# A change to a kernel

A Trainium2 kernel in Tile. Each change is traced through the code before it is run; then its result is given, and at the end why.

## The inputs

From the reference program:

~~~python
D_MODEL = 1024
BATCH = 1
SEQ = 512
DEPTH = 2
CHUNK = 64
Q_BLOCK = 128
ROPE_THETA = 10000.0
NORM_EPS = 1e-6
F32 = jnp.float32
SSM_HEAD_DIM = 64
SSM_HEADS = D_MODEL // SSM_HEAD_DIM
SSM_INNER = SSM_HEADS * SSM_HEAD_DIM
SSM_STATE = 128
SSM_GROUPS = 2
CONV_WIDTH = 4
SSM_CONV_CH = SSM_INNER + 2 * SSM_GROUPS * SSM_STATE
DIFF_HEAD_DIM = 64
DIFF_HEADS = D_MODEL // (2 * DIFF_HEAD_DIM)
DIFF_WIDTH = DIFF_HEADS * 2 * DIFF_HEAD_DIM
EVEN_SIZES = (SSM_INNER, SSM_CONV_CH, SSM_HEADS, DIFF_WIDTH, DIFF_WIDTH, DIFF_WIDTH)
EVEN_IN = SSM_INNER + SSM_CONV_CH + SSM_HEADS + 3 * DIFF_WIDTH
EVEN_MIX = SSM_INNER + DIFF_WIDTH
S5_WIDTH = D_MODEL // 2
S5_GROUP = 16
S5_GROUPS = S5_WIDTH // S5_GROUP
S5_STATE = 64
MLA_HEADS = 8
MLA_NOPE = 64
MLA_ROPE = 32
MLA_V = 64
MLA_Q_RANK = 384
MLA_KV_RANK = 256
MLA_WIDTH = MLA_HEADS * MLA_V
ODD_SIZES = (S5_WIDTH, MLA_Q_RANK, MLA_KV_RANK, MLA_ROPE)
ODD_IN = S5_WIDTH + MLA_Q_RANK + MLA_KV_RANK + MLA_ROPE
~~~

The reference program's inputs, by name, type and shape:

~~~text
x: float32 [1, 512, 1024]
positions: int32 [1, 512]
norm_mix: float32 [2, 1024]
ev_w_in: float32 [1, 1024, 5648]
ev_conv_w: float32 [1, 4, 1536]
ev_conv_b: float32 [1, 1536]
ev_dt_bias: float32 [1, 16]
ev_a_log: float32 [1, 16]
ev_d_skip: float32 [1, 16]
ev_gate_norm: float32 [1, 1024]
ev_lambdas: float32 [1, 4, 64]
ev_subln: float32 [1, 128]
ev_w_out: float32 [1, 2048, 1024]
od_w_in: float32 [1, 1024, 1184]
od_lam_re: float32 [1, 32, 64]
od_lam_im: float32 [1, 32, 64]
od_log_step: float32 [1, 32]
od_b_re: float32 [1, 32, 64, 16]
od_b_im: float32 [1, 32, 64, 16]
od_c_re: float32 [1, 32, 16, 64]
od_c_im: float32 [1, 32, 16, 64]
od_d_skip: float32 [1, 512]
od_w_glu: float32 [1, 512, 512]
od_b_glu: float32 [1, 512]
od_q_norm: float32 [1, 384]
od_w_uq: float32 [1, 384, 768]
od_kv_norm: float32 [1, 256]
od_w_ukv: float32 [1, 256, 1024]
od_w_out: float32 [1, 1024, 1024]
norm_ffn: float32 [2, 1024]
ffn_gate: float32 [2, 1024, 2816]
ffn_up: float32 [2, 1024, 2816]
ffn_down: float32 [2, 2816, 1024]
norm_final: float32 [1024]
~~~

## The kernel

This version passes the check below. Parts that the changes do not touch are left out, as marked.

~~~python
import math
from contextlib import ExitStack
import numpy as np
import concourse.bass as bass
import concourse.tile as tile
from concourse import mybir
from concourse._compat import with_exitstack
F32 = mybir.dt.float32
F32R = mybir.dt.float32r
BF16 = mybir.dt.bfloat16
I32 = mybir.dt.int32
AF = mybir.ActivationFunctionType
# ... lines 13 to 15 left out
P = 128
T = 512
# ... lines 18 to 98 left out
def _bc(ap, shape, axis):
    return ap.unsqueeze(axis).broadcast_to(shape)
class Trunk:
# ... lines 102 to 107 left out
    def pool(self, ctx, name, bufs=1, space=None):
# ... lines 109 to 119 left out
    def ps(self, tag):
        return self.t(self.pp[tag], [P, T], tag)
# ... lines 122 to 125 left out
        raw = self.t(self.wraw, [P, 2048], "raw")
# ... lines 127 to 129 left out
    def wsplit(self, raw, o, nk, cw, keep=None):
# ... lines 131 to 204 left out
        held, self.held = self.held, None
        for evac, ps in held:
            evac(ps)
    def drive(self, items):
        us = [x for x in items if isinstance(x, dict)]
        nxt = {id(u): v for u, v in zip(us, us[1:])}
        seen = set()
        for u in us:
            if u["keep"] is None or u["keep"] not in seen:
                self.left[u["key"]] = self.left.get(u["key"], 0) + 1
            seen.add(u["keep"])
        self.order = list(self.left)
        self.prep(us[0])
        for x in items:
            if isinstance(x, dict):
                if id(x) in nxt:
                    self.prep(nxt[id(x)])
                self.fetch()
                self.compute(x)
            else:
                x()
        self.flush()
# ... lines 227 to 272 left out
    def rstd_tm(self, acc, n, tag="rs", pre=None, scale=1.0):
# ... lines 274 to 288 left out
    def rstd_row(self, rtm, dst=None):
        nc = self.nc
        ps = self.sm_tile()
        for b in range(4):
            nc.tensor.matmul(ps[:, b * P:(b + 1) * P], lhsT=rtm[:, b:b + 1].broadcast_to([P, P]), rhs=self.ident,
# ... lines 294 to 326 left out
    def setup(self):
# ... lines 328 to 330 left out
        pad = self.pool(ctx, "pad")
        self.hp = self.pool(ctx, "hp")
        self.xnp = self.pool(ctx, "xnp")
        self.tmp = self.pool(ctx, "tmp")
        self.wraw = self.pool(ctx, "wraw", 2)
        self.whl = self.pool(ctx, "whl", 2)
        nc.gpsimd.memset(self.t(pad, [P, PAD], "pad")[:, 0:1], 0.0)
        self.pp = {n: self.pool(ctx, "ps_" + n, b, PSUM) for n, b in (("mm", 2), ("sc", 2), ("tp", 2), ("po", 2))}
        self.n_unit = 0
        self.raws, self.kept, self.left = {}, {}, {}
        self.queue, self.held = [], None
        self.cst_sb = self.t(cp, [P, NCST], "cst")
        self.par_sb = self.t(cp, [P, NPAR], "par")
        nc.scalar.dma_start(out=self.par_sb, in_=self.a["par"])
        nc.scalar.dma_start(out=self.cst_sb, in_=self.a["cst"])
        self.ident = self.cst("ident")
        self.ones = self.t(cp, [P, P], "ones")
        nc.gpsimd.memset(self.ones, 1.0)
        self.mrow = self.t(cp, [1, P], "mrow", BF16)
        nc.gpsimd.memset(self.mrow[:, 0:64], 1.0)
        nc.gpsimd.memset(self.mrow[:, 64:128], 0.0)
        self.nrow = self.t(cp, [1, 64], "nrow", BF16)
        nc.gpsimd.memset(self.nrow, NEG)
        self.rowb = self.t(cp, [P, 32], "rowb")
        nc.scalar.dma_start(out=self.rowb, in_=self.a["rowp"].broadcast_to([P, 32]))
        self.sel = self.t(cp, [64, 16], "sel", F32R)
        nc.scalar.copy(out=self.sel, in_=self.cst("sel")[0:64, :])
        self.halfpi = self.t(cp, [P, 1], "hpi")
        nc.gpsimd.memset(self.halfpi, math.pi / 2)
        self.h = [self.t(self.hp, [P, T], f"h{i}") for i in range(KD)]
        self.xn = [None] * KD
        nc.sync.dma_start(out=self.h[0], in_=self.a["xt"][0:P, :])
    def load_x(self):
        nc = self.nc
        for i in range(KD):
            if i:
                nc.sync.dma_start(out=self.h[i], in_=self.a["xt"][i * P:(i + 1) * P, :])
            if i == 3:
                self.raws["bc0"] = self.wload("bc0")
        for i in range(KD):
            self.xn[i] = self.split_x(self.xnp, f"x{i}", self.h[i], self.par("nm0", i))
    def first_squares(self, sq):
        nc = self.nc
        for i in range(KD):
            nc.scalar.activation(out=sq[i], in_=self.h[i], func=AF.Square)
            if i % 2:
                nc.vector.tensor_tensor(out=sq[i], in0=sq[i], in1=sq[i - 1], op=ALU.add)
                if i > 1:
                    nc.vector.tensor_tensor(out=sq[i], in0=sq[i], in1=sq[i - 2], op=ALU.add)
        return {"acc": sq[KD - 1]}
    @staticmethod
    def run(gen):
        for _ in gen:
            pass
    def turns(self, f, ang, tmp, w=T, pool=False):
        v = self.nc.vector
        e = self.nc.gpsimd if pool else v
        hi, lo, g, r = tmp
        v.tensor_copy(out=hi, in_=ang)
        hf = hi.bitcast(F32)
        e.tensor_tensor(out=lo, in0=ang, in1=hf, op=ALU.subtract)
        for n, (src, c) in enumerate(((hf, INV2PI[0]), (lo, INV2PI[0]), (hf, INV2PI[1]))):
            yield
            v.tensor_scalar(out=g, in0=src, scalar1=c, scalar2=None, op0=ALU.mult)
            v.tensor_scalar(out=r, in0=g, scalar1=MAGIC, scalar2=MAGIC, op0=ALU.add, op1=ALU.subtract)
            if n == 0:
                e.tensor_tensor(out=f, in0=g, in1=r, op=ALU.subtract)
            else:
                e.tensor_tensor(out=g, in0=g, in1=r, op=ALU.subtract)
                e.tensor_tensor(out=f, in0=f, in1=g, op=ALU.add)
        yield
        v.scalar_tensor_tensor(out=f, in0=lo, scalar=INV2PI[1], in1=f, op0=ALU.mult, op1=ALU.add)
        v.scalar_tensor_tensor(out=f, in0=ang, scalar=INV2PI[2], in1=f, op0=ALU.mult, op1=ALU.add)
        self.wrap(f, r, pool)
    def wrap(self, f, r, pool=False):
        v = self.nc.vector
        e = self.nc.gpsimd if pool else v
        v.tensor_scalar(out=r, in0=f, scalar1=MAGIC, scalar2=MAGIC, op0=ALU.add, op1=ALU.subtract)
        e.tensor_tensor(out=f, in0=f, in1=r, op=ALU.subtract)
        v.tensor_scalar(out=f, in0=f, scalar1=-0.4999999, scalar2=0.4999999, op0=ALU.max, op1=ALU.min)
# ... lines 411 to 419 stand in the diff
        self.sincos(cos, cos, sin, sg, tmp[1])
    def sincos(self, f, cos, sin, sg, tmp):
        nc = self.nc
        nc.scalar.activation(out=sin, in_=f, func=AF.Sin, scale=sg)
        nc.scalar.activation(out=tmp, in_=f, func=AF.Abs)
        nc.scalar.activation(out=cos, in_=tmp, func=AF.Sin, bias=self.halfpi, scale=-2.0 * math.pi)
    def even(self, E):
        nc, a = self.nc, self.a
        V, A, G, PE = nc.vector, nc.scalar, nc.gpsimd, nc.tensor
        ident = self.ident
        xs8 = lambda: self.xn
        ctx = ExitStack()
        sp = ssp = None
        def t2(tag, dt=F32, bufs=None):
            return self.t(sp, [P, T], tag, dt, bufs)
        def sm(tag, w=64, dt=F32, bufs=None):
            return self.t(ssp, [P, w], "s_" + tag, dt, bufs)
        def start():
            nonlocal sp, ssp
            sp, ssp = self.pool(ctx, "ev"), self.pool(ctx, "evs")
            self.load_x()
            self.held = []
        def first_norm():
            E["st"] = self.first_squares([t2(x) for x in ("hs00", "hs01", "hs02", "hs10", "hs11", "hs12", "fx0",
                                                          "fx1")])
            E["mask"] = sm("mask", P)
            nc.sync.dma_start(out=E["mask"], in_=a["mask"])
            self.norm_done(E)
            self.rope = {n: self.t(self.cp, [P, T], "rope_" + n) for n in ("cos", "sin")}
            tq = [t2("qa0", F32R if i == 2 else F32, 2) for i in range(2)]
            tq += [t2("qa1", F32R if i == 0 else F32, 2) for i in range(2)] + [t2("eb1")]
            E["rope"] = self.rope_tables(self.rope["cos"], self.rope["sin"], self.cst("if64"), self.cst("sg64"), tq, True)
        def rope_step():
            next(E["rope"], None)
        def ropes():
            for n in ("cos", "sin"):
                V.tensor_tensor(out=self.rope[n], in0=self.rope[n], in1=E["rbc"], op=ALU.mult)
        def raw_tile():
            return self.t(ssp, [P, T + 4], "qraw", bufs=2)
        def lam():
            lp = sm("lp", 2)
            V.memset(lp, 0.0)
            lam4 = self.par("lam", 0, 4)
            V.tensor_tensor(out=lp[0:64, :], in0=lam4[0:64, 0:4:2], in1=lam4[0:64, 1:4:2], op=ALU.mult)
            psl = self.sm_tile()
            PE.matmul(psl[:, 0:2], lhsT=self.ones, rhs=lp, start=True, stop=True)
            le = sm("le", 2)
            A.activation(out=le, in_=psl[:, 0:2], func=AF.Exp)
            E["nlam"] = sm("nlam", 1)
            V.scalar_tensor_tensor(out=E["nlam"], in0=le[:, 1:2], scalar=-LAM_INIT, in1=le[:, 0:1], op0=ALU.add,
                                   op1=ALU.subtract)
        def ev_dt(_, ps):
            E["dt16"] = t2("eb0")[0:16, :]
            A.copy(out=E["dt16"], in_=ps[:16, :])
            self.later(1, steps1)
            self.later(5, steps2)
            self.later(6, steps3)
        def steps1():
            psd = self.sm_tile()
            for b in range(4):
                PE.transpose(psd[:, b * 16:(b + 1) * 16], E["dt16"][:, b * P:(b + 1) * P], ident[0:16, 0:16])
            xv = sm("xv")
            for b in range(4):
                V.scalar_tensor_tensor(out=xv[:, b * 16:(b + 1) * 16], in0=psd[:, b * 16:(b + 1) * 16],
                                       scalar=E["rtm"][:, b:b + 1], in1=self.rowb[:, 0:16], op0=ALU.mult,
                                       op1=ALU.add)
            e, w, z, z2, pl = (sm(n) for n in ("e", "w", "z", "z2", "pl"))
            V.scalar_tensor_tensor(out=w, in0=xv, scalar=-1.0, in1=xv, op0=ALU.mult, op1=ALU.min)
            A.activation(out=e, in_=w, func=AF.Exp)
            V.tensor_scalar(out=w, in0=e, scalar1=2.0, scalar2=None, op0=ALU.add)
            V.reciprocal(out=w, in_=w)
            V.tensor_tensor(out=z, in0=e, in1=w, op=ALU.mult)
            V.tensor_tensor(out=z2, in0=z, in1=z, op=ALU.mult)
            V.tensor_scalar(out=pl, in0=z2, scalar1=2.0 / 17, scalar2=2.0 / 15, op0=ALU.mult, op1=ALU.add)
            for c in (13, 11, 9, 7, 5, 3, 1):
                V.tensor_tensor(out=pl, in0=pl, in1=z2, op=ALU.mult)
                V.tensor_scalar(out=pl, in0=pl, scalar1=2.0 / c, scalar2=None, op0=ALU.add)
            V.tensor_tensor(out=pl, in0=pl, in1=z, op=ALU.mult)
            dtm = E["dtm"] = sm("dtm")
            V.scalar_tensor_tensor(out=dtm, in0=xv, scalar=0.0, in1=pl, op0=ALU.max, op1=ALU.add)
# ... lines 500 to 583 left out
        def head_decay(h, eb):
            ps = self.ps("sc")
            PE.matmul(ps, lhsT=self.sel[:, h:h + 1].broadcast_to([64, P]), rhs=E["acsr"], start=True, stop=True)
# ... lines 587 to 601 left out
        def pair_out(i, eb, ms):
# ... lines 603 to 607 left out
            for c in range(4):
                for hh in range(2):
                    co = ((2 * i + hh) % 8) * 64
                    PE.matmul(py[hh * 64:hh * 64 + 64, c * P:(c + 1) * P], lhsT=xdt[g][c][:, co:co + 64],
                              rhs=ms[hh][:, c * P:(c + 1) * P], start=True, stop=True)
# ... lines 613 to 640 left out
        W = {}
# ... lines 642 to 645 left out
                    ps = self.ps("mm" if p or half else "sc")
# ... lines 647 to 711 left out
        def scores(hd, qb):
            (qa, q2), (k1, k2) = qs[hd], ks[hd]
            if qb == 3:
                W["ss", hd] = sm("ss", 8, bufs=2)
            ss = W["ss", hd]
            n = (qb + 1) * P
            qsl = slice(qb * P, (qb + 1) * P)
            nm = sm("nmx", 2, bufs=2)
            pp = W["pp", hd, qb] = [t2(((("md1", "xs7"), ("hs12", "pp1")) if hd > 2 else (("md1", "fx0"), ("fx1", "pp1")))[c][qb % 2])
                                    for c in range(2)]
            for c in range(2):
# ... lines 723 to 726 left out
                A.activation(out=pp[c][:, :n], in_=ps[:, :n], func=AF.Exp, bias=nm[:, c:c + 1],
                             accum_out=ss[:, 2 * qb + c:2 * qb + c + 1])
            rr = sm("rr", 1, bufs=2)
            V.reciprocal(out=rr, in_=ss[:, 2 * qb + 1:2 * qb + 2])
            V.scalar_tensor_tensor(out=rr, in0=ss[:, 2 * qb:2 * qb + 1], scalar=E["nlam"], in1=rr, op0=ALU.mult,
                                   op1=ALU.mult)
            V.scalar_tensor_tensor(out=pp[0][:, :n], in0=pp[1][:, :n], scalar=rr, in1=pp[0][:, :n], op0=ALU.mult,
                                   op1=ALU.add)
        def flip(hd, qb):
            n = (qb + 1) * P
            pp = W["pp", hd, qb]
            tp = self.sm_tile()
            for kb in range(qb + 1):
                PE.transpose(tp[:, kb * P:(kb + 1) * P], pp[0][:, kb * P:(kb + 1) * P], ident)
            pt = W["pt", hd, qb] = t2(("eb1", "hs11")[qb % 2])
            A.copy(out=pt[:, :n], in_=tp[:, :n])
        def attend(hd, qb):
            if qb == 3:
                W["po", hd] = self.ps("po")
                W["sq", hd] = sm("sq", 4, bufs=2)
            po, s2, pt = W["po", hd], W["sq", hd], W["pt", hd, qb]
            qsl = slice(qb * P, (qb + 1) * P)
            for kb in range(qb + 1):
                o = (kb % 2) * 256 + (hd % 2) * P
                PE.matmul(po[:, qsl], lhsT=pt[:, kb * P:(kb + 1) * P], rhs=vt[hd - hd % 2 + kb // 2][:, o:o + P],
                          start=kb == 0, stop=kb == qb)
            junk = sm("junk", P)
            A.activation(out=junk[:, 0:P], in_=po[:, qsl], func=AF.Square, accum_out=s2[:, qb:qb + 1])
            if qb > 0:
                return
            ss = W["ss", hd]
# ... lines 758 to 766 left out
            o = W["o", hd] = t2("eb0")
            V.tensor_tensor(out=o.rearrange("p (b d) -> p b d", b=4), in0=po.rearrange("p (b d) -> p b d", b=4),
                            in1=_bc(fac, [P, 4, P], 2), op=ALU.mult)
        def attend_end(hd):
            o = W["o", hd]
# ... lines 772 to 794 left out
        items = [start] + self.units("dt", 1, xs8, ev_dt, tags=mt) + [first_norm]
        items += self.units("bc", 4, xs8, ev_xbc, 1, tags=mt, j0=8)
        rs = rope_step
        items += ux[:2] + [L(bc_work, 0), rs] + ux[2:3] + [rs] + ux[3:4] + [L(bc_work, 1), rs]
        items += ux[4:5] + [rs, mask_rows] + self.weave(ux[5:], [L(make_xdt, 0, 0), rs] + [L(make_xdt, 0, c) for c in (1, 2, 3)])
# ... lines 800 to 807 left out
        for hd in range(8):
            for qb in (3, 2, 1, 0):
                steps.append((hd, qb))
# ... lines 811 to 858 left out
        items, j0 = [], 0
# ... lines 860 to 893 left out
            ps = self.ps("mm")
# ... lines 895 to 922 left out
    def finish(self, hf):
# ... lines 924 to 932 left out
        r = self.rsqrt_small(ms, 2, "rs")
# ... lines 934 to 961 left out
    def s5_prep(self, sp, tp):
# ... lines 963 to 966 left out
        raw = self.t(tp, [P, 4, 16, 16], "bcraw")
# ... lines 968 to 1032 left out
        S["tt"], S["rc"], S["rs"] = [None] * 4, [None] * 4, [None] * 4
# ... lines 1034 to 1053 left out
        for Q in range(4):
            q0 = 4 * Q
            e = [self.t(tp, [P, 4, 4, 32], f"p_e{ri}") for ri in range(2)]
            cx = [self.t(sp, [P, 4, 5, 32], f"cx{ri}{Q}") for ri in range(2)]
            for x in e + cx:
                V.memset(x, 0.0)
            yield from expand(e, lambda j: co[:, 0, j, q0:q0 + 4], lambda j: co[:, 1, j, q0:q0 + 4], 4,
                   [raw[:, 0, q0:q0 + 4, :], raw[:, 1, q0:q0 + 4, :]], False)
            yield
            yield from expand(cx, lambda j: pw[:, 0, j, q0:q0 + 4], lambda j: pw[:, 1, j, q0:q0 + 4], 5,
                   [raw[:, 2, q0:q0 + 4, :], raw[:, 3, q0:q0 + 4, :]], True)
            yield
            for ri in range(2):
                ps = self.sm_tile()
                for q in range(4):
                    PE.transpose(ps[:, q * P:(q + 1) * P], e[ri][:, q].rearrange("p i c -> p (i c)"), self.ident)
                S["b"][ri][Q] = self.t(sp, [P, T], f"b{ri}{Q}")
                A.copy(out=S["b"][ri][Q], in_=ps)
                S["cx"][ri][Q] = cx[ri]
            pk = self.sm_tile()
            for ri in range(2):
                for q in range(4):
                    PE.matmul(pk[32 * q:32 * q + 32, 0:P], lhsT=e[ri][:, q, 3, :],
                              rhs=cx[ri][:, q, 0:4, :].rearrange("p j c -> p (j c)"), start=ri == 0, stop=ri == 1)
            tt = S["tt"][Q] = self.t(sp, [P, 4, P], f"tt{Q}")
            G.memset(tt, 0.0)
            for i in range(4):
                for q in range(4):
                    A.copy(out=tt[32 * i:32 * i + 32, q, 32 * i:P], in_=pk[32 * q:32 * q + 32, 0:P - 32 * i])
            yield
            c_, s_ = self.t(sp, [P, 4, P], f"rc{Q}"), self.t(sp, [P, 4, P], f"rs{Q}")
            ci = _bc(cidx, [P, 4, P], 1)
            V.tensor_tensor(out=s_, in0=_bc(f4h.bitcast(F32)[:, q0:q0 + 4], [P, 4, P], 2), in1=ci, op=ALU.mult)
            V.tensor_scalar(out=c_, in0=s_, scalar1=MAGIC, scalar2=MAGIC, op0=ALU.add, op1=ALU.subtract)
            V.tensor_tensor(out=s_, in0=s_, in1=c_, op=ALU.subtract)
            V.tensor_tensor(out=c_, in0=_bc(f4l[:, q0:q0 + 4], [P, 4, P], 2), in1=ci, op=ALU.mult)
            V.tensor_tensor(out=c_, in0=c_, in1=s_, op=ALU.add)
            self.wrap(c_, s_)
            yield
            rt = self.t(tp, [P, 4, P], "p_rt")
            A.activation(out=s_, in_=c_, func=AF.Sin, scale=2.0 * math.pi)
            A.activation(out=rt, in_=c_, func=AF.Abs)
            A.activation(out=c_, in_=rt, func=AF.Sin, bias=self.halfpi, scale=-2.0 * math.pi)
            S["rc"][Q], S["rs"][Q] = c_, s_
            yield
        self.rope = {n: self.t(self.cp, [P, T], "rope_" + n) for n in ("cos", "sin")}
        b4 = raw.rearrange("p a q h -> p (a q h)")
        tq = [x.rearrange("p a b c -> p (a b c)") for x in e]
        tq += [self.t(tp, [P, 4, P], "p_rt", F32R).rearrange("p a b -> p (a b)"), b4[:, 0:T], b4[:, T:2 * T]]
        yield from self.rope_tables(self.rope["cos"], self.rope["sin"], self.cst("if32"), self.cst("sg32"), tq)
    def odd(self, E):
        nc, a = self.nc, self.a
        V, A, G, PE = nc.vector, nc.scalar, nc.gpsimd, nc.tensor
        ident = self.ident
        xs8 = lambda: self.xn
        ctx = ExitStack()
        sp = None
        def start():
            nonlocal sp
            sp = self.pool(ctx, "od")
            self.dram = self.pool(ctx, "swap", space=bass.MemoryType.DRAM)
            self.norm_done(E)
        def t2(tag, dt=F32, bufs=None, shape=None):
            return self.t(sp, shape or [P, T], tag, dt, bufs)
        def t5(tag, dt=F32):
            return self.t(E["s5p"], [P, T], tag, dt)
        u4, yf = [None] * 4, [None] * 4
        def ev_u(Q, ps):
            us = t2("us", bufs=2)
            V.tensor_tensor(out=us.rearrange("p (i c) -> p i c", i=4), in0=ps.rearrange("p (c i) -> p i c", i=4),
                            in1=E["rbc"].rearrange("p (c i) -> p i c", i=4), op=ALU.mult)
            u4[Q] = t2(f"u4{Q}", shape=[P, 4, P])
            self.regroup(u4[Q], us)
        def v4(x):
            return x.rearrange("p (q c) -> p q c", q=4)[:, :, 0:P - 1]
        def s5a(Q):
            S = self.s5
            pb = [self.ps("po") for _ in range(2)]
            for ri in range(2):
                for q in range(4):
                    PE.matmul(pb[ri][:, q * P:(q + 1) * P], lhsT=S["b"][ri][Q][:, q * P:(q + 1) * P],
                              rhs=u4[Q][:, q, :], start=True, stop=True)
# ... lines 1136 to 1142 stand in the diff
            V.tensor_tensor(out=t[1], in0=pb[1], in1=s_, op=ALU.mult)
            V.tensor_tensor(out=t[2], in0=pb[1], in1=c_, op=ALU.mult)
            V.tensor_tensor(out=t[3], in0=pb[0], in1=s_, op=ALU.mult)
            self.padd(t[0], t[0], t[1])
            self.padd(t[2], t[2], t[3], ALU.subtract)
            yield
            for q in range(4):
                for x in (t[0], t[2]):
                    V.tensor_tensor_scan(x[:, q * P:(q + 1) * P],
                                         S["r4"][:, 4 * Q + q:4 * Q + q + 1].broadcast_to([P, P]),
                                         x[:, q * P:(q + 1) * P], 0.0, op0=ALU.mult, op1=ALU.add)
            yield
            if Q == 1:
                hr, hi = (t5(f"b{ri}0").rearrange("p (q c) -> p q c", q=4) for ri in range(2))
            elif Q == 3:
                hr, hi = (t2(f"t{ri}", shape=[P, 4, P]) for ri in range(2))
            else:
                hr, hi = t2("hr", shape=[P, 4, P]), t2("hi", shape=[P, 4, P])
            G.memset(hr[:, :, 0:1], 0.0)
            G.memset(hi[:, :, 0:1], 0.0)
            V.tensor_tensor(out=hr[:, :, 1:P], in0=v4(t[0]), in1=v4(c_), op=ALU.mult)
            G.tensor_tensor(out=v4(t[1]), in0=v4(t[2]), in1=v4(s_), op=ALU.mult)
            V.tensor_tensor(out=hi[:, :, 1:P], in0=v4(t[2]), in1=v4(c_), op=ALU.mult)
            G.tensor_tensor(out=v4(t[3]), in0=v4(t[0]), in1=v4(s_), op=ALU.mult)
            V.tensor_tensor(out=hr[:, :, 1:P], in0=hr[:, :, 1:P], in1=v4(t[1]), op=ALU.subtract)
            G.tensor_tensor(out=hi[:, :, 1:P], in0=hi[:, :, 1:P], in1=v4(t[3]), op=ALU.add)
            yield
            ps = self.ps("sc")
            for q in range(4):
                o = ps[:, q * P:(q + 1) * P]
                PE.matmul(o, lhsT=S["tt"][Q][:, q, :], rhs=u4[Q][:, q, :], start=True, stop=False)
                PE.matmul(o, lhsT=S["cx"][0][Q][:, q, 1:5, :].rearrange("p j c -> p (j c)"), rhs=hr[:, q, :],
                          start=False, stop=False)
                PE.matmul(o, lhsT=S["cx"][1][Q][:, q, 1:5, :].rearrange("p j c -> p (j c)"), rhs=hi[:, q, :],
                          start=False, stop=True)
            yy = t2("us", bufs=2)
            for q in range(4):
                sl = slice(q * P, (q + 1) * P)
                V.scalar_tensor_tensor(out=yy[:, sl], in0=u4[Q][:, q, :], scalar=self.par("d4", 4 * Q + q),
                                       in1=ps[:, sl], op0=ALU.mult, op1=ALU.add)
            A.activation(out=yy, in_=yy, func=AF.Gelu_apprx_tanh)
            yf[Q] = t2(f"yf{Q}")
            self.regroup(yf[Q].rearrange("p (j c) -> p j c", j=4), yy)
        cq, ck = [None] * 3, [None] * 2
        sq_, sk_ = {"acc": None}, {"acc": None}
        def ev_c(lst, tag, st_, gain):
            def f_(j, ps):
                lst[j] = self.split_x(sp, f"{tag}{j}", ps, self.par(gain, j))
                if tag == "cq":
                    self.stat_add(st_, ps, sp, "scq")
                else:
                    self.stat_add(st_, ps)
            return f_
        def rot(raw, n, dst):
            sw = t2("hi")
            V.stream_shuffle(out=sw[0:n], in_=raw[0:n], mask=[(k + 16) % 32 for k in range(32)])
            G.tensor_tensor(out=dst, in0=raw[0:n], in1=self.rope["cos"][0:n], op=ALU.mult)
            V.tensor_tensor(out=sw[0:n], in0=sw[0:n], in1=self.rope["sin"][0:n], op=ALU.mult)
            G.tensor_tensor(out=dst, in0=dst, in1=sw[0:n], op=ALU.add)
        def ev_kr(_, ps):
            x = t2("us", bufs=2)[0:32, :]
            V.tensor_tensor(out=x, in0=ps[0:32, :], in1=E["rbc"][0:32, :], op=ALU.mult)
            E["krot"] = t5("cx10")[0:32, :]
            rot(x, 32, E["krot"])
        def rows_k():
            E["rk"] = self.rstd_tm(sk_["acc"], 256, "rk", E["rtm"])
        def rows_k2():
            E["rkb"] = self.rstd_row(E["rk"], self.t(self.stp, [P, T], "sacc"))
        def rows_q():
            E["rq"] = self.rstd_tm(sq_["acc"], 384, "rq", E["rtm"], 96.0 ** -0.5)
        def rows_q2():
            E["rqb"] = self.rstd_row(E["rq"], t2("scq"))
        vt = [None] * 4
        def values(hi, lo):
            for b in range(4):
                ps = self.ps("sc")
                bs = slice(b * P, (b + 1) * P)
                for k in range(2):
                    PE.matmul(ps, lhsT=ck[k][0][:, bs], rhs=hi[:, k, :], start=k == 0, stop=False)
                    PE.matmul(ps, lhsT=ck[k][1][:, bs], rhs=hi[:, k, :], start=False, stop=False)
                    PE.matmul(ps, lhsT=ck[k][0][:, bs], rhs=lo[:, k, :], start=False, stop=k == 1)
                vt[b] = t5(f"b0{b}")
                A.activation(out=vt[b], in_=ps, func=AF.Identity, scale=E["rk"][:, b:b + 1])
        qr, qk = [None, None], [None] * 4
        def ev_qr(half):
            def f_(ps):
                x = t2("us", bufs=2)
                V.tensor_tensor(out=x, in0=ps, in1=E["rqb"], op=ALU.mult)
                qr[half] = t5(f"tt{2 + half}")
                rot(x, P, qr[half])
            return f_
        def ev_qk(m, n):
            def f_(ps):
                if qk[m] is None:
                    qk[m] = [None, None]
                if m < 2:
                    x = [t5(f"{('b1', 'rc')[n]}{2 * (m % 2) + hh}") for hh in range(2)]
                    for hh in range(2):
                        A.dma_start(out=x[hh][96:100, :], in_=a["cmask"][4 * n:4 * n + 4, :])
                else:
                    x = qk[m - 2][n]
                qk[m][n] = x
                for hh in range(2):
                    rw = slice(64 * hh, 64 * hh + 64)
                    V.tensor_tensor(out=x[hh][0:64, :], in0=ps[rw, :], in1=E[("rqb", "rkb")[n]][rw, :], op=ALU.mult)
                    h4 = (2 * m + hh) % 4
                    src = qr[m // 2][32 * h4:32 * h4 + 32, :] if n == 0 else E["krot"]
                    A.copy(out=x[hh][64:96, :], in_=src)
            return f_
        yd = [None] * 4
        W = {}
        def scores(m, qb):
            n = (qb + 1) * P
            nm, ss, rr = (self.t(self.stp, [P, 2], x, bufs=2) for x in ("nmx", "ssum", "rsum"))
            pp = W["pp", m, qb] = [t5(f"rs{2 * (qb % 2) + hh}") for hh in range(2)]
            for hh in range(2):
                ps = self.ps("sc")
                PE.matmul(ps[:, :n], lhsT=qk[m][0][hh][0:100, qb * P:(qb + 1) * P],
                          rhs=qk[m][1][hh][0:100, :n], start=True, stop=True)
                V.tensor_reduce(out=nm[:, hh:hh + 1], in_=ps[:, :n], axis=AX.X, op=ALU.max, negate=True)
                A.activation(out=pp[hh][:, :n], in_=ps[:, :n], func=AF.Exp, bias=nm[:, hh:hh + 1],
                             accum_out=ss[:, hh:hh + 1])
            V.reciprocal(out=rr, in_=ss)
            V.tensor_scalar(out=pp[0][:, :n], in0=pp[0][:, :n], scalar1=rr[:, 0:1], scalar2=None, op0=ALU.mult)
            A.mul(out=pp[1][:, :n], in_=pp[1][:, :n], mul=rr[:, 1:2])
        def flip(m, qb):
            n = (qb + 1) * P
            pp = W["pp", m, qb]
            pt = W["pt", m, qb] = [t5(f"tt{hh}") if qb % 2 else t2(f"u4{hh}") for hh in range(2)]
            for hh in range(2):
                tp = self.sm_tile()
                for kb in range(qb + 1):
                    PE.transpose(tp[:, kb * P:(kb + 1) * P], pp[hh][:, kb * P:(kb + 1) * P], ident)
                (A.copy if hh else V.tensor_copy)(out=pt[hh][:, :n], in_=tp[:, :n])
        def attend(m, qb):
            if qb == 3:
                W["po", m] = self.ps("po")
            po, pt = W["po", m], W["pt", m, qb]
            for kb in range(qb + 1):
                for hh in range(2):
                    h = 2 * m + hh
                    PE.matmul(po[64 * hh:64 * hh + 64, qb * P:(qb + 1) * P], lhsT=vt[kb][:, 64 * h:64 * h + 64],
                              rhs=pt[hh][:, kb * P:(kb + 1) * P], start=kb == 0, stop=kb == qb)
            if qb:
                return
            hi, lo = (t5(f"cx{n}{3 - m}", F32R) for n in range(2))
            A.copy(out=hi, in_=po)
            V.tensor_tensor(out=lo, in0=po, in1=hi.bitcast(F32), op=ALU.subtract)
            yd[m] = (hi, lo)
        yh, yc = [None] * 4, [None] * 4
        def y_split(Q):
            yh[Q] = self.split_x(self.xnp, f"x{Q}", yf[Q], None)
        def ev_glu(j, ps):
            sg = t2("us", bufs=2)
            A.activation(out=sg, in_=ps, func=AF.Sigmoid, bias=self.par("bglu", j))
            V.tensor_tensor(out=sg, in0=sg, in1=yf[j], op=ALU.mult)
            hi, lo = t2(f"t{j}", F32R), t2(("hr", "hi", "u42", "u43")[j], F32R)
            perm = sg.rearrange("p (i c) -> p c i", i=4)
            hv, lv = (x.rearrange("p (c i) -> p c i", i=4) for x in (hi, lo))
            A.copy(out=hv, in_=perm)
            V.tensor_tensor(out=lv, in0=perm, in1=hv.bitcast(F32), op=ALU.subtract)
            yc[j] = (hi, lo)
        def ev_oc(j, ps):
            V.tensor_tensor(out=self.h[j], in0=self.h[j], in1=ps, op=ALU.add)
        st2 = E["st2"] = {"acc": None}
        def ev_od(j, ps):
            V.tensor_tensor(out=self.h[j], in0=self.h[j], in1=ps, op=ALU.add)
            self.norm_in(j, st2, "nf1")
        L = lambda f, *x: (lambda *y: f(*x, *y))
        mt = ("mm", "sc")
        uu = self.units("u", 4, xs8, ev_u, tags=mt)
        uck = self.units("ck", 2, xs8, ev_c(ck, "ck", sk_, "kn"))
        ec = ev_c(cq, "cq", sq_, "qn")
        ucq = self.units("cq", 2, xs8, ec) + [self.unit("cr", 0, xs8, L(ec, 2))]
        ukr = [self.unit("cr", 1, xs8, L(ev_kr, 0))]
        lq, lk = lambda: cq, lambda: ck
        def uqr(half):
            return self.unit(("vq", "qn0")[half], (1, 4)[half], lq, ev_qr(half))
        def uqk(m):
            return [self.unit(f"qn{m - m % 2}", 2 * (m % 2) + n, (lq, lk)[n], ev_qk(m, n)) for n in range(2)]
        uv = self.unit("vq", 0, None, None, body=values)
        gens = {}
        def s5(*Qs):
            def f_():
                for Q in Qs:
                    if Q not in gens:
                        gens[Q] = s5a(Q)
                    next(gens[Q], None)
            return f_
        items = [start] + uu[:3] + [s5(0), uu[3], s5(0), uck[0], s5(1, 0), uck[1], lambda: self.later(2, rows_k, rows_k2),
                                    s5(1), ucq[0], s5(1), s5(0), ucq[1], s5(2), ucq[2], s5(2, 1),
                                    lambda: self.later(1, rows_q)]
        qk0, qk1 = uqk(0), uqk(1)
        items += ukr + [s5(3, 2), uv, s5(3, 2), qk0[1], qk1[1], rows_q2, uqr(0), s5(3), qk0[0], s5(3), qk1[0], uqr(1)]
        steps = [(m, qb) for m in range(4) for qb in (3, 2, 1, 0)]
        def stage(n):
            def f_():
                if n % 2 == 0 and 0 <= n - 4 < 16:
                    attend(*steps[n - 4])
                    attend(*steps[n - 3])
                if 0 <= n - 2 < 16:
                    flip(*steps[n - 2])
                if n < 16:
                    scores(*steps[n])
            return f_
        ug = self.units("gl", 4, lambda: yh, ev_glu, 4)
        uc = self.units("yc", 8, lambda: yc, ev_oc, 4)
        at = [stage(n) for n in range(19)]
        items += [L(y_split, Q) for Q in range(4)] + ug + at[:4]
        items += self.weave(uqk(2), at[4:8])
        items += self.weave(uc[:3] + uqk(3), at[8:12])
        items += self.weave(uc[3:], at[12:])
        items += self.units("yd", 8, lambda: yd, ev_od, 4)
        items += [self.flush, ctx.close]
        return items
@with_exitstack
def tile_trunk(ctx, tc, a, out):
    k = Trunk(ctx, tc, a, out)
    k.setup()
    E0, E1, E2, E3 = {}, {}, {}, {}
    c2, c3, c4 = ExitStack(), ExitStack(), ExitStack()
    def open_s5():
        E2["s5p"] = k.pool(c2, "s5")
        E2["prep"] = k.s5_prep(E2["s5p"], k.pool(c3, "s5t"))
        E1["st"] = E0["st2"]
    def back():
        next(E2["prep"], None)
    def close_s5t():
        for _ in E2["prep"]:
            pass
        c3.close()
        E2["st"] = E1["st2"]
    def open_fin():
        c2.close()
        k.finp = k.pool(c4, "fin")
        k.otm = k.t(k.finp, [P, 4, D], "otm")
        E3["st"] = E2["st2"]
# ... lines 1380 to 1386 stand in the diff
def pack(i):
    i = {k: np.asarray(v) for k, v in i.items()}
    f = np.float32
    par = np.zeros((P, NPAR), f)
    def put(n, v):
        o, w = PAR[n]
        par[:v.shape[0], o:o + w] = v
    put("nm0", _cols(i["norm_mix"][0]))
    put("nm1", _cols(i["norm_mix"][1]))
    put("nf0", _cols(i["norm_ffn"][0]))
    put("nf1", _cols(i["norm_ffn"][1]))
    put("nfin", _cols(i["norm_final"]))
    put("gn", _cols(i["ev_gate_norm"][0]))
    put("cw", _cols(i["ev_conv_w"][0]))
    put("cb", _cols(i["ev_conv_b"][0]))
    put("dsk", _cols(np.repeat(i["ev_d_skip"][0], 64)))
    put("sub", _cols(i["ev_subln"][0]))
    put("lam", i["ev_lambdas"][0].T)
    put("qn", _cols(i["od_q_norm"][0]))
    put("kn", _cols(i["od_kv_norm"][0]))
    put("bglu", _cols(i["od_b_glu"][0]))
    put("lre", _cols(i["od_lam_re"][0]))
    put("lim", _cols(i["od_lam_im"][0]))
    put("lst", _cols(np.repeat(i["od_log_step"][0], 64)))
    put("d4", np.tile(i["od_d_skip"][0].reshape(16, 32).T, (4, 1)))
    cst = np.zeros((P, NCST), f)
    def putc(n, v):
        o, w = CST[n]
        cst[:, o:o + w] = v
    r = np.arange(P)
    putc("ident", np.eye(P))
    mask = (r[:, None] <= r[None, :]).astype(f)
    cidx = np.ascontiguousarray(np.broadcast_to(r[None, :], (P, P))).astype(f)
    if64 = (10000.0 ** (-np.arange(32) * (2.0 / 64))).astype(f)
    if32 = (10000.0 ** (-np.arange(16) * (2.0 / 32))).astype(f)
    putc("if64", if64[r % 32][:, None])
    putc("if32", if32[r % 16][:, None])
    tp = f(2.0 * math.pi)
    putc("sg64", np.where(r % 64 < 32, -tp, tp)[:, None])
    putc("sg32", np.where(r % 32 < 16, -tp, tp)[:, None])
    cm = np.zeros((8, T), f)
    for b in range(4):
        cm[b, P * b:P * b + 64] = 1.0
        cm[4 + b, P * b + 64:P * b + P] = NEG
    putc("sel", (r[:, None] % 32 == np.arange(16)[None, :]) & (r[:, None] < 64))
    rowp = np.concatenate([i["ev_dt_bias"][0], i["ev_a_log"][0]])[None, :]
    bc = np.concatenate([_t16(i["od_b_re"][0]), _t16(i["od_b_im"][0]),
                         _t16(i["od_c_re"][0].transpose(0, 2, 1)), _t16(i["od_c_im"][0].transpose(0, 2, 1))], axis=1)
    arrays = {"xt": i["x"][0].T, "positions": i["positions"], "par": par, "cst": cst, "mask": mask, "cidx": cidx,
              "rowp": rowp, "s5bc": bc, "cmask": cm}
    mats = {n: i[n][0] for n in ("ev_w_in", "ev_w_out", "od_w_in", "od_w_glu", "od_w_uq", "od_w_ukv", "od_w_out")}
    for n in ("ffn_gate", "ffn_up", "ffn_down"):
        mats[n + "0"], mats[n + "1"] = i[n]
    flat = {}
    for f_, parts in CHUNKS.values():
        flat.setdefault(f_, []).append(np.concatenate(
            [mats[n][k0 * P:(k0 + nk) * P, cc].reshape(nk, P, -1).transpose(1, 0, 2).reshape(P, -1)
             for n, k0, nk, cc in parts], axis=1).ravel())
    for f_, v in flat.items():
        arrays[f_] = np.concatenate(v)
    return {k: np.ascontiguousarray(v) for k, v in arrays.items()}
def _t16(v):
    return v.reshape(16, P, 16).transpose(1, 0, 2).reshape(P, 256)
def kernel(**inputs):
    import concourse.bacc as _bacc
    import concourse.tile as _tile
    from concourse.bass_utils import run_bass_kernel_spmd as _run
    arrays = pack(inputs)
    nc = _bacc.Bacc("TRN2", target_bir_lowering=False, num_devices=1, dynamic_dma_scratch_size=1024)
    aps, feed = {}, {}
    for n, v in arrays.items():
        feed[f"in_{n}_dram"] = v
        aps[n] = nc.dram_tensor(f"in_{n}_dram", v.shape, mybir.dt.from_np(v.dtype), kind="ExternalInput").ap()
    out = nc.dram_tensor("out_0_dram", (T, D), F32, kind="ExternalOutput").ap()
    with _tile.TileContext(nc) as tc:
        tile_trunk(tc, aps, out)
    r = _run(nc, [feed], core_ids=[0])
    return r.results[0]["out_0_dram"].reshape(1, T, D)
~~~

## The check

Each version is built for the chip and then run in the instruction-level simulator with its race detector on. The run must end, and the outputs must be finite and agree with the reference within bounds. A version can fail by a data race, a semaphore race, a deadlock, NaN or inf, wrong values, a read of memory that it has not written, or a refusal by the build. The simulator fills memory that was never written with NaN and refuses most reads of bytes that still belong to an earlier tile. Tile gives a tile its slot at its first write; tiles of one tag take their slots in the order in which the code first writes them, while other ready work may be reordered; a deadlock over slots is found when the kernel is built. The race detector takes semaphore waits and drains, with what follows from them, as order. Queue order serves between TensorE's matmuls and transposes, except in the row-tile case below; on another engine it does not order a compute instruction's write after an earlier compute instruction's read, whatever the distance. It also counts as data races, when nothing orders them, two engines on one PSUM bank and 32-partition quadrant, reads included; two matmuls from different row tiles of one tiling mode into one bank and quadrant; and two Pool instructions in which different Q7 cores both read or both write the same 16 partitions, the cores being counted from each operand's start partition. A wait on an engine's compute instruction covers its earlier compute instructions. Most reads of SBUF or PSUM bytes last written under another tensor's name are refused, padding included.

## Change 1, to the kernel above

~~~diff
--- before.py
+++ after.py
@@ -411,9 +411,9 @@
     def rope_tables(self, cos, sin, invf, sg, tmp, pool=False):
         nc = self.nc
         posi = tmp[0].bitcast(I32)
-        self.tc.keep_in_program_order(nc.scalar.dma_start(out=posi, in_=self.a["positions"].broadcast_to([P, T])))
+        nc.scalar.dma_start(out=posi, in_=self.a["positions"].broadcast_to([P, T]))
         ang = tmp[1]
-        self.tc.keep_in_program_order(nc.vector.tensor_copy(out=ang, in_=posi))
+        nc.vector.tensor_copy(out=ang, in_=posi)
         nc.vector.tensor_scalar(out=ang, in0=ang, scalar1=invf, scalar2=None, op0=ALU.mult)
         yield from self.turns(cos, ang, tmp[2:5] + [tmp[0]], T, pool)
         yield
@@ -1136,7 +1136,7 @@
             c_, s_ = (S[n][Q].rearrange("p q c -> p (q c)") for n in ("rc", "rs"))
             t = [t2(x, F32R if Q == 1 else F32) if Q < 3 else t5(x)
                  for x in (("t0", "t1", "t2", "t3"), ("cq1h", "cq1l", "cq2h", "cq2l"), ("t0", "t1", "t2", "t3"),
-                           ("rc0", "rs0", "rc1", "rs1"))[Q]]
+                           ("tt0", "rs0", "tt1", "rs1"))[Q]]
             if Q == 1:
                 t = [x.bitcast(F32) for x in t]
             V.tensor_tensor(out=t[0], in0=pb[0], in1=c_, op=ALU.mult)
@@ -1380,7 +1380,8 @@
     items = k.even(E0) + [open_s5] + k.ffn(0, E1, "nm1", back) + [close_s5t]
     items += k.odd(E2) + [open_fin] + k.ffn(1, E3, "nfin")
     k.fin = [[], []]
-    k.drive(items)
+    with tc.manual_schedule(engines={mybir.EngineType.DVE}):
+        k.drive(items)
     c4.close()
 def _cols(v):
     return np.ascontiguousarray(np.asarray(v).reshape(-1, P).T)
~~~

### Trace

1. The diff, hunk by hunk.
 - `rope_tables`: the `positions` DMA into `posi` (a view of `tmp[0]`) and the copy into `ang` (`tmp[1]`) lose `keep_in_program_order`.
 - `s5a`, Q=3: the four temporaries from `t5` move from tags rc0, rs0, rc1, rs1 to tt0, rs0, tt1, rs1, in pool s5.
 - `tile_trunk`: `k.drive(items)` runs under `manual_schedule` for DVE, so Vector instructions keep code order. Other engines keep the scheduler's order.

2. `rope_tables`. Does anything still order the copy after the DMA? The copy reads `posi`, the bytes the DMA writes, under the same tile. Tile tracks that read-after-write and emits the semaphore. The next line reads and writes `ang` in place, also tracked. The wrapper only steered position in the schedule. In `s5_prep`, `tmp[0]` and `tmp[1]` are `e[0]` and `e[1]`, last read by the Q=3 transposes and the `pk` matmuls; the DMA write waits for those readers. No data fault here.

3. To judge tags in `s5a`, its segments are counted. A runs to the `padd` calls, B is the scans, C computes `hr` and `hi`, D does the matmuls and output. The `items` list gives: 0A, uu[3], 0B, uck[0], 1A 0C, uck[1], 1B, ucq[0], 1C, 0D, ucq[1], 2A, ucq[2], 2B 1D, ukr, 3A 2C, uv, 3B 2D, qk0[1], qk1[1], rows_q2, uqr(0), 3C, qk0[0], 3D, qk1[0], uqr(1).

4. Are the new tags tt0 and tt1 free at 3A? `S["tt"][0]` has its last read in 0D and `S["tt"][1]` in 1D, both before 3A. Both old and new tiles hold 512 fp32 per partition (`[P, 4, P]` against `[P, T]`), so there is no growth. The next users are `flip` with odd qb, `t5(f"tt{hh}")`, in stages placed after 3D. `qr` takes tt2 in uqr(0), after 2D, and tt3 in uqr(1), after 3D. rs0 and rs1 were last read in 0C and 1C. The swap holds up.

5. What did the old tags do? qk0[1] is `ev_qk(0, 1)`, taking `rc0` and `rc1` for x. Under the old tags, t[0] and t[2] sat there until 3C, after that evacuation in code order. A free DVE queue can run 3C first; a fixed one cannot. The swap removes this pair.

6. Do other tiles have that shape? qk1[1] is `ev_qk(1, 1)`: `('b1', 'rc')[n]` with n=1 and `2 * (m % 2) + hh` gives rc2 and rc3. These come from `t5`, pool `E["s5p"]`, the pool in which `s5_prep` allocated `S["rc"][Q]` as `rc{Q}`, bufs default 1. rc2 was last read in 2C, so it is free. rc3 is `c_` of s5a(3).

7. When is rc3 last read? 3C has `V.tensor_tensor(out=hr[:, :, 1:P], in0=v4(t[0]), in1=v4(c_), op=ALU.mult)` and the same for `hi`, both on Vector. 3C comes after qk1[1], rows_q2 and uqr(0) in `items`.

8. Where does the evacuation of qk1[1] fall? The body of `compute` is left out. Whether evacuation happens at once or after the next unit, uqr(0) has gone by before 3C, so it precedes 3C. Only a delay of two or more further units would alter this.

9. The two orders put together. `ev_qk(1, 1)` at hh=1 issues `V.tensor_tensor(out=x[hh][0:64, :], ...)` into the new rc3 tile. That tile takes its slot at its first write, by this or by `A.dma_start(out=x[hh][96:100, :], ...)`. The one rc3 slot is released only after the 3C reads of the old tile. DVE code order puts 3C behind the write to the new tile. The write waits for the slot, the slot for 3C, and 3C for the write: a closed cycle. Formerly 3C could be pulled ahead on DVE.

10. Remaining tags, briefly. b10 to b13 for n=0 are past 3A. `vt` uses b00 to b03, whose last readers are 3A and, for the Q=1 `hr` in b00, 1D. `krot` in cx10 follows 0D. For Q=3, `hr` and `hi` in t0 and t1 follow 2C. None adds a cycle. Much of `even` is left out and is not judged.

11. Weighing: hunks one and two look sound alone. Fixing DVE order closes the rc3 cycle on every schedule, and the slot allocator should meet it at build time, before any value is computed. The forecast is a deadlock; the residual doubt is the unseen evacuation delay.

Verdict before the run: it deadlocks (chance of passing: 6 in 100).

### Result

The version deadlocked.

~~~text
DeadlockException: Deadlock detected!
Tile rc3_1588_8420 (needed by I-8422, InstDMACopy from kernel.py::1241) is waiting for a slot of tag 'rc3' of pool 's5' (bufs=1); all of that tag's slots are held by rc3_1417_7546.
Tile mm_1601_8470 (needed by I-8471, InstMatmult from kernel.py::145) is waiting for a slot of tag 'mm' of pool 'ps_mm' (bufs=2); all of that tag's slots are held by mm_1586_8412, mm_1593_8438.
Tile whi_1608_8514 (needed by I-8516, InstTensorCopy from kernel.py::137) is waiting for a slot of tag 'whi' of pool 'whl' (bufs=2); all of that tag's slots are held by whi_1591_8434, whi_1599_8466.
Tile raw_1610_8518 (needed by I-8519, InstDMACopy from kernel.py::127) is waiting for a slot of tag 'raw' of pool 'wraw' (bufs=2); all of that tag's slots are held by raw_1532_8146, raw_1585_8410.
If the tiles on a line above must be live at the same time, raise bufs= for their tag or give some of them another tag.
  line 1462, in kernel: with _tile.TileContext(nc) as tc:
~~~

## Trying a fix

Step 9 found it: rc3_1588_8420, wanted by I-8422, the DMA of `ev_qk(1, 1)`, waits for rc3_1417_7546, which segment 3C still reads behind that evacuation in fixed DVE order. The `manual_schedule` line set it off; 3C must precede `qk1[1]`.

~~~diff
--- before.py
+++ after.py
@@ -1334,5 +1334,5 @@
                                     lambda: self.later(1, rows_q)]
         qk0, qk1 = uqk(0), uqk(1)
-        items += ukr + [s5(3, 2), uv, s5(3, 2), qk0[1], qk1[1], rows_q2, uqr(0), s5(3), qk0[0], s5(3), qk1[0], uqr(1)]
+        items += ukr + [s5(3, 2), uv, s5(3, 2), qk0[1], s5(3), qk1[1], rows_q2, uqr(0), qk0[0], s5(3), qk1[0], uqr(1)]
         steps = [(m, qb) for m in range(4) for qb in (3, 2, 1, 0)]
         def stage(n):
~~~

With 3C ahead of `qk1[1]`, every DVE read of the old rc3 precedes the DVE write that needs its slot. The count of `s5(3)` calls and the place of 3D stay, and no tag or space is added. t0 and t1 are free after 2C. The printed attention stages read each reused tag before its next writer. The risk left is a later cycle in unseen evacuation, `ffn` or `finish` code, which this deadlock would have hidden. Chance of passing: 76 in 100.

The patched version passed the check.

The run confirms that moving 3C ahead of `qk1[1]` clears the deadlock and that no further one shows; it proves no hunk of the change alone, and the patched version was not run on a chip. The patch cures the fault and adds no wait beyond program order. It gives up placing 3C after `uqr(0)`. The tag choice in `ev_qk` is another place to mend.

## Why change 1 failed

A tile can take a single-slot tag only when all accesses of the old tile are done. On an engine held to code order, each of those accesses that runs there therefore has to come before any instruction there that needs the new tile. The first-write rule comes from the stated check, and the release after the last access is how Tile frees a slot. Before the change, DVE was free to run the third segment first.

On a chip. The build stops while the instructions are being ordered, so no program exists and nothing reaches a chip.

The trace in hindsight. Step 9 decided it, on the segment order of step 3 and the readers of step 7. Step 8 rested on the left-out body of `compute`; the deadlock, and the pass once the third segment was moved, bear out that the evacuation came before that segment. Step 9 left open which write asks first for the slot; the message names the DMA. The patched version keeps `tt0` and `tt1` and leaves out the `keep_in_program_order` calls, and it passed, which agrees with steps 2 and 4. The trace named no second fault, and none showed.

To carry over. When an engine is pinned to program order, check every tag whose slots are reused across interleaved work. The old tile's accesses on that engine, and any instruction there for which its accesses on other engines wait, must come, in code order, before any instruction there that needs the new tile in that slot, directly or through another engine.
